# A change to a kernel

A Trainium2 kernel in Tile. Each change is traced through the code before it is run; then its result is given, and at the end why.

## The inputs

From the reference program:

~~~python
D_MODEL = 1024
BATCH = 1
SEQ = 256
DEPTH = 2
HEAD_DIM = 64
MOBA_HEADS = 4
DIFF_HEADS = 4
DSA_HEADS = 4
DIFF_V_DIM = 2 * HEAD_DIM
IDX_HEADS = 8
IDX_DIM = 64
MOBA_BLOCK = 256
MOBA_TOPK = 3
DSA_TOPK_MAX = 256
ROPE_THETA = 10000.0
EPS = 1e-6
Q_BLOCK = 128
MOBA_Q_CHUNK = 32
D_FF = -(-8 * D_MODEL // (3 * 256)) * 256
MOBA_W = MOBA_HEADS * HEAD_DIM
DIFF_QK_W = DIFF_HEADS * 2 * HEAD_DIM
DIFF_V_W = DIFF_HEADS * DIFF_V_DIM
DSA_W = DSA_HEADS * HEAD_DIM
IDX_Q_W = IDX_HEADS * IDX_DIM
MIX_W = MOBA_W + DIFF_V_W + DSA_W
IN_COLS = 3 * MOBA_W + 2 * DIFF_QK_W + DIFF_V_W + 3 * DSA_W + IDX_Q_W + IDX_DIM + IDX_HEADS
kernel_name = "hybrid_moba_diff_dsa_block"
_drawn_inputs = setup_inputs
def setup_inputs(seed: int = 0) -> dict:
    key = jax.random.key(seed)
    ks = jax.random.split(key, 12)
    f32 = jnp.float32
    def nrm(k, shape, scale):
        return jax.random.normal(k, shape, f32) * scale
    return {
        "x": nrm(ks[0], (BATCH, SEQ, D_MODEL), 1.0),
        "attn_norm_g": 1.0 + nrm(ks[1], (DEPTH, D_MODEL), 0.05),
        "w_in": nrm(ks[2], (DEPTH, D_MODEL, IN_COLS), D_MODEL ** -0.5),
        "q_norm_g": 1.0 + nrm(ks[3], (DEPTH, 3, HEAD_DIM), 0.05),
        "k_norm_g": 1.0 + nrm(ks[4], (DEPTH, 3, HEAD_DIM), 0.05),
        "diff_lambda": nrm(ks[5], (DEPTH, 4, HEAD_DIM), 0.1),
        "diff_subln_g": 1.0 + nrm(ks[6], (DEPTH, DIFF_V_DIM), 0.05),
        "w_out": nrm(ks[7], (DEPTH, MIX_W, D_MODEL), MIX_W ** -0.5),
        "ffn_norm_g": 1.0 + nrm(ks[8], (DEPTH, D_MODEL), 0.05),
        "w_gate": nrm(ks[9], (DEPTH, D_MODEL, D_FF), D_MODEL ** -0.5),
        "w_up": nrm(ks[10], (DEPTH, D_MODEL, D_FF), D_MODEL ** -0.5),
        "w_down": nrm(ks[11], (DEPTH, D_FF, D_MODEL), D_FF ** -0.5),
    }
def setup_inputs(seed=0):
    import zlib
    import numpy as np
    out = dict(_drawn_inputs(seed))
    spreads = {}
    factors = {}
    for name, (base, spread) in spreads.items():
        noise = np.random.default_rng([zlib.crc32(name.encode()), seed]).standard_normal(out[name].shape)
        drawn = base * np.exp(spread * noise) if base else spread * noise
        out[name] = __import__('jax').numpy.asarray(drawn.astype(out[name].dtype))
    for name, factor in factors.items():
        out[name] = (out[name] * factor).astype(out[name].dtype)
    return out
~~~

## The kernel

This version passes the check below. Lines that stand in the diff are not repeated here, as marked.

~~~python
import math
from contextlib import ExitStack
import concourse.bass as bass
import concourse.tile as tile
from concourse import mybir
from concourse.masks import make_identity
from concourse._compat import with_exitstack
F32 = mybir.dt.float32
F32R = mybir.dt.float32r
AF = mybir.ActivationFunctionType
OP = mybir.AluOpType
AX = mybir.AxisListType
P = 128
D = 1024
KT = D // P
S = 256
NT = S // P
HD = 64
DFF = 2816
FC = 256
NFC = DFF // FC
EPS = 1e-6
NEG = -1.0e30
NEG_IDX = -3.0e38
TOPK = S // 4
# ... lines 26 to 38 stand in the diff
    tc: tile.TileContext,
    x_in: bass.AP,
    attn_norm_g: bass.AP,
    w_in: bass.AP,
    q_norm_g: bass.AP,
    k_norm_g: bass.AP,
    diff_lambda: bass.AP,
    diff_subln_g: bass.AP,
    w_out: bass.AP,
    ffn_norm_g: bass.AP,
    w_gate: bass.AP,
    w_up: bass.AP,
    w_down: bass.AP,
    rope: bass.AP,
    causal: bass.AP,
    out: bass.AP,
):
    nc = tc.nc
    depth = w_in.shape[0]
    x_in = x_in[0]
    out = out[0]
    const = ctx.enter_context(tc.tile_pool(name="const", bufs=1))
    wraw = ctx.enter_context(tc.tile_pool(name="wraw", bufs=3))
    wsplit = ctx.enter_context(tc.tile_pool(name="wsplit", bufs=4))
    act = ctx.enter_context(tc.tile_pool(name="act", bufs=1))
    qk = ctx.enter_context(tc.tile_pool(name="qk", bufs=1))
    tmp = ctx.enter_context(tc.tile_pool(name="tmp", bufs=2))
    ps_acc = ctx.enter_context(tc.tile_pool(name="ps_acc", bufs=4, space=bass.MemoryType.PSUM))
    ps_wk = ctx.enter_context(tc.tile_pool(name="ps_wk", bufs=4, space=bass.MemoryType.PSUM))
    uid = [0]
    def nm(s):
        uid[0] += 1
        return f"{s}_{uid[0]}"
    def acc_bank():
        return ps_acc.tile([P, 512], F32, tag="acc", name=nm("acc"))
    def wk_bank():
        return ps_wk.tile([P, 512], F32, tag="wk", name=nm("wk"))
    xt = [act.tile([P, D], F32, tag=f"x{t}", name=f"x{t}") for t in range(NT)]
    for t in range(NT):
        nc.sync.dma_start(xt[t], x_in[t * P : (t + 1) * P, :])
    ident = const.tile([P, P], F32, tag="ident", name="ident")
    make_identity(nc, ident)
    grows = const.tile([2 * depth * KT + depth, P], F32, tag="grows", name="grows")
    nc.scalar.dma_start(grows[0 : depth * KT, :], attn_norm_g.rearrange("l (k p) -> (l k) p", p=P))
    nc.scalar.dma_start(
        grows[depth * KT : 2 * depth * KT, :], ffn_norm_g.rearrange("l (k p) -> (l k) p", p=P)
    )
    nc.scalar.dma_start(grows[2 * depth * KT :, :], diff_subln_g)
    ropes = const.tile([P, NT, 2, HD], F32, tag="ropes", name="ropes")
    nc.scalar.dma_start(ropes, rope.rearrange("(t p) s d -> p t s d", p=P))
    gqk = const.tile([P, 2, depth * 3 * HD], F32, tag="gqk", name="gqk")
    nc.scalar.dma_start(gqk[:, 0, :], q_norm_g.rearrange("l j d -> (l j d)").partition_broadcast(P))
    nc.scalar.dma_start(gqk[:, 1, :], k_norm_g.rearrange("l j d -> (l j d)").partition_broadcast(P))
    pens = const.tile([P, 2, S], F32, tag="pens", name="pens")
    nc.scalar.dma_start(pens, causal.rearrange("s p k -> p s k"))
    lamb = const.tile([P, depth, 4, HD], F32, tag="lamb", name="lamb")
    nc.scalar.dma_start(
        lamb.rearrange("p l f d -> p (l f d)"),
        diff_lambda.rearrange("l f d -> (l f d)").partition_broadcast(P),
    )
    nhalf = const.tile([P, 8], F32, tag="nhalf", name="nhalf")
    nc.gpsimd.memset(nhalf, -0.5)
    gcol = const.tile([P, 2 * depth * KT + depth], F32, tag="gcol", name="gcol")
    ngr = 2 * depth * KT + depth
    pg = wk_bank()
    nc.tensor.transpose(pg[:, :ngr], grows, ident[:ngr, :ngr])
    nc.vector.tensor_copy(gcol, pg[:, :ngr])
    nlam = const.tile([P, depth], F32, tag="nlam", name="nlam")
    lsum = const.tile([P, 2 * depth], F32, tag="lsum", name="lsum")
    lexp = const.tile([P, 2 * depth], F32, tag="lexp", name="lexp")
    ljunk = const.tile([P, HD], F32, tag="ljunk", name="ljunk")
    for l in range(depth):
        for e in range(2):
            nc.vector.tensor_tensor_reduce(
                ljunk, lamb[:, l, 2 * e, :], lamb[:, l, 2 * e + 1, :], scale=1.0, scalar=0.0,
                op0=OP.mult, op1=OP.add, accum_out=lsum[:, 2 * l + e : 2 * l + e + 1],
            )
    nc.scalar.activation(lexp, lsum, AF.Exp)
    for l in range(depth):
        lam_init = 0.8 - 0.6 * math.exp(-0.3 * l)
        nc.vector.scalar_tensor_tensor(
            nlam[:, l : l + 1], lexp[:, 2 * l + 1 : 2 * l + 2], -lam_init, lexp[:, 2 * l : 2 * l + 1],
            op0=OP.add, op1=OP.subtract,
        )
        c = 2 * depth * KT + l
        nc.vector.tensor_scalar_mul(gcol[:, c : c + 1], gcol[:, c : c + 1], 1.0 - lam_init)
# ... lines 125 to 133 stand in the diff
        n = len(kts) * w
        raw = wraw.tile([P, 2048], F32, tag="raw", name=nm("raw"))
        nc.sync.dma_start(
# ... lines 137 to 147 stand in the diff
            nc.sync.dma_start(
                rv[:, :, s, :],
                w[l, kts[0] * P : (kts[-1] + 1) * P, fc * FC : (fc + 1) * FC].rearrange(
# ... lines 151 to 159 stand in the diff
        nc.tensor.matmul(o, aH[:, kt, tok], wH[:, k, cols], start=start, stop=False)
        nc.tensor.matmul(o, aH[:, kt, tok], wL[:, k, cols], start=False, stop=False)
        nc.tensor.matmul(o, aL[:, kt, tok], wH[:, k, cols], start=False, stop=stop)
    def rsqrt_mean(dst, ssum, n, inv):
        nc.gpsimd.tensor_scalar(dst, ssum, inv, EPS, op0=OP.mult, op1=OP.add)
        nc.gpsimd.tensor_tensor(dst, dst, nhalf[:, :n], op=OP.pow)
    def norm_transpose(g0, hT, t):
        hH, hL = hT
        tok = slice(t * P, (t + 1) * P)
        for half in range(2):
            b = wk_bank().rearrange("p (k q) -> p k q", q=P)
            for j in range(4):
                kt = 4 * half + j
                nc.tensor.transpose(b[:, j, :], xt[t][:, kt * P : (kt + 1) * P], ident)
            xg = tmp.tile([P, 4, P], F32, tag="w2", bufs=4, name=nm("xg"))
            nc.vector.tensor_mul(
                xg, b, gcol[:, g0 + 4 * half : g0 + 4 * half + 4].unsqueeze(2).to_broadcast([P, 4, P])
            )
            ks = slice(4 * half, 4 * half + 4)
            nc.scalar.activation(hH[:, ks, tok], xg, AF.Copy)
            nc.vector.tensor_sub(hL[:, ks, tok], xg, hH[:, ks, tok].bitcast(F32))
        junk = tmp.tile([P, D], F32, tag="junk", name=nm("junk"), bufs=1)
        ss = tmp.tile([P, 1], F32, tag="ss", name=nm("ss"), bufs=4)
        nc.scalar.activation(junk, xt[t], AF.Square, accum_out=ss)
# ... lines 184 to 189 stand in the diff
        gl = gqk[:, :, l * 3 * HD : (l + 1) * 3 * HD].rearrange("p s (j d) -> p s j d", d=HD)
        for t in range(NT):
            for s in range(2):
# ... lines 193 to 227 stand in the diff
                dst, b, rx[t], cv.unsqueeze(1).to_broadcast([P, nh, HD]), op0=OP.mult, op1=OP.mult
            )
            for a, o in ((0, 32), (32, 0)):
                nc.vector.scalar_tensor_tensor(
                    bb[:, :nh, a : a + 32], b[:, :, o : o + 32], rx[t],
                    sv[:, a : a + 32].unsqueeze(1).to_broadcast([P, nh, 32]),
# ... lines 234 to 274 stand in the diff
            nc.vector.tensor_tensor_reduce(
# ... lines 276 to 514 stand in the diff
                nc.vector.scalar_tensor_tensor(
                    ff, b[:, FC : 2 * FC], r2[t], sg, op0=OP.mult, op1=OP.mult
                )
# ... lines 518 to 528 stand in the diff
                cs = slice(512 * hf, 512 * hf + 512)
                nc.vector.tensor_add(xt[t][:, cs], xt[t][:, cs], dacc[t][hf])
                if l == depth - 1:
                    nc.sync.dma_start(out[t * P : (t + 1) * P, cs], xt[t][:, cs])
_INS = [
    "x", "attn_norm_g", "w_in", "q_norm_g", "k_norm_g", "diff_lambda", "diff_subln_g",
    "w_out", "ffn_norm_g", "w_gate", "w_up", "w_down",
]
_OUTS = [((1, 256, 1024), "float32")]
def _tables():
    import numpy as np
    inv = (1.0 / np.power(10000.0, np.arange(0, HD, 2, dtype=np.float64) / HD)).astype(np.float32)
    ang = (np.arange(S, dtype=np.float32)[:, None] * inv[None, :]).astype(np.float64)
    c, s = np.cos(ang), np.sin(ang)
    rope = np.stack(
        [np.concatenate([c, c], 1), np.concatenate([-s, s], 1)], axis=1
    ).astype(np.float32)
    blk = np.tril(np.ones((P, P), bool))
    keep = np.concatenate([np.ones((P, P), bool), blk], axis=1)
    causal = np.stack(
        [np.where(keep, 0.0, NEG), np.where(keep, 0.0, NEG_IDX)]
    ).astype(np.float32)
    return {"rope": rope, "causal": causal}
def kernel(**inputs):
    import numpy as _np
    import concourse.bacc as _bacc
    import concourse.tile as _tile
    from concourse import mybir as _mybir
    from concourse.bass_utils import run_bass_kernel_spmd as _run
    nc = _bacc.Bacc("TRN2", target_bir_lowering=False, num_devices=1)
    arrays, args = {}, []
    named = {n: _np.ascontiguousarray(inputs[n]) for n in _INS}
    named.update(_tables())
    for name, a in named.items():
        arrays[f"in_{name}_dram"] = a
        args.append(
            nc.dram_tensor(f"in_{name}_dram", a.shape, _mybir.dt.from_np(a.dtype), kind="ExternalInput").ap()
        )
    for i, (shape, dtype) in enumerate(_OUTS):
        dt = _mybir.dt.from_np(_np.dtype(dtype))
        args.append(nc.dram_tensor(f"out_{i}_dram", shape, dt, kind="ExternalOutput").ap())
    with _tile.TileContext(nc) as tc:
        hybrid_block(tc, *args)
    r = _run(nc, [arrays], core_ids=[0])
    return r.results[0]["out_0_dram"]
~~~

## The check

Each version is built for the chip and then run in the instruction-level simulator with its race detector on. The run must end, and the outputs must be finite and agree with the reference within bounds. A version can fail by a data race, a semaphore race, a deadlock, NaN or inf, wrong values, a read of memory that it has not written, or a refusal by the build. The simulator fills memory that was never written with NaN and refuses most reads of bytes that still belong to an earlier tile. Tile gives a tile its slot at its first write; tiles of one tag take their slots in the order in which the code first writes them, while other ready work may be reordered; a deadlock over slots is found when the kernel is built.

## Change 1, to the kernel above

~~~diff
--- before.py
+++ after.py
@@ -26,13 +26,15 @@
 CHUNKS = {
     "idx": (3200, 3656),
     "sv_iq": (2816, 3200),
-    "sqk": (2304, 2816),
     "dq": (768, 1280),
     "dk": (1280, 1792),
+    "sqk": (2304, 2816),
+    "mqk": (0, 512),
     "dv": (1792, 2304),
-    "mqk": (0, 512),
     "mv": (512, 768),
 }
+OUT_ORDER = [(6, 7), (2, 3), (4, 5), (0, 1)]
+AHEAD = 3
 @with_exitstack
 def hybrid_block(
     ctx: ExitStack,
@@ -125,9 +127,8 @@
     def split(raw, n):
         h = wsplit.tile([P, 2048], F32R, tag="wh", name=nm("wh"))
         lo = wsplit.tile([P, 2048], F32R, tag="wl", name=nm("wl"))
-        with tc.high_priority():
-            nc.scalar.activation(h[:, :n], raw[:, :n], AF.Copy)
-            nc.vector.tensor_sub(lo[:, :n], raw[:, :n], h[:, :n].bitcast(F32))
+        nc.scalar.activation(h[:, :n], raw[:, :n], AF.Copy)
+        nc.vector.tensor_sub(lo[:, :n], raw[:, :n], h[:, :n].bitcast(F32))
         return h, lo
     def load_cols(src, kts, c0, c1):
         w = c1 - c0
@@ -137,11 +138,9 @@
             raw[:, :n].rearrange("p (k c) -> p k c", c=w),
             src[kts[0] * P : (kts[-1] + 1) * P, c0:c1].rearrange("(k p) c -> p k c", p=P),
         )
-        h, lo = split(raw, n)
-        v = lambda t: t[:, :n].rearrange("p (k c) -> p k c", c=w)
-        return v(h), v(lo)
+        return tuple(v[:, :n].rearrange("p (k c) -> p k c", c=w) for v in split(raw, n))
     def load_gu(l, fc, kts):
-        n = len(kts) * 512
+        n = len(kts) * 2 * FC
         raw = wraw.tile([P, 2048], F32, tag="raw", name=nm("raw"))
         rv = raw[:, :n].rearrange("p (k s c) -> p k s c", s=2, c=FC)
         for s, w in enumerate((w_gate, w_up)):
@@ -151,9 +150,44 @@
                     "(k p) c -> p k c", p=P
                 ),
             )
-        h, lo = split(raw, n)
-        v = lambda t: t[:, :n].rearrange("p (k c) -> p k c", c=512)
-        return v(h), v(lo)
+        return tuple(v[:, :n].rearrange("p (k c) -> p k c", c=2 * FC) for v in split(raw, n))
+    lo4, hi4 = [0, 1, 2, 3], [4, 5, 6, 7]
+    plan = []
+    for l in range(depth):
+        for name, (c0, c1) in CHUNKS.items():
+            for kts in ([lo4, hi4] if c1 - c0 > 256 else [lo4 + hi4]):
+                plan.append(((l, name, kts[0]), load_cols, (w_in[l], kts, c0, c1)))
+        for kts in OUT_ORDER:
+            plan.append(((l, "out", kts[0]), load_cols, (w_out[l], kts, 0, D)))
+        for fc in range(NFC + 1):
+            if fc < NFC:
+                for kts in (lo4, hi4):
+                    plan.append(((l, "gu", fc, kts[0]), load_gu, (l, fc, kts)))
+            if fc > 0:
+                plan.append(
+                    ((l, "down", fc - 1), load_cols, (w_down[l], [2 * fc - 2, 2 * fc - 1], 0, D))
+                )
+    where = {key: n for n, (key, _, _) in enumerate(plan)}
+    loaded = {}
+    issued = [0]
+    def weight(*key):
+        n = where[key]
+        while issued[0] < min(len(plan), n + 1 + AHEAD):
+            k, fn, args = plan[issued[0]]
+            loaded[k] = fn(*args)
+            issued[0] += 1
+        return loaded.pop(key)
+    side = []
+    def pump(n):
+        while n > 0 and side:
+            try:
+                next(side[0])
+                n -= 1
+            except StopIteration:
+                side.pop(0)
+    def drain():
+        while side:
+            pump(1)
     def mm3(o, aT, kt, tok, w, k, cols, start, stop):
         aH, aL = aT
         wH, wL = w
@@ -184,6 +218,16 @@
         r = tmp.tile([P, 1], F32, tag="rx", name=nm("rx"), bufs=4)
         rsqrt_mean(r, ss, 1, 1.0 / D)
         return r
+    def heads(ap):
+        return ap.rearrange("p (h d) -> p h d", d=HD)
+    def kspan(t):
+        return P * (t + 1)
+    def toks(t):
+        return slice(t * P, (t + 1) * P)
+    def causal_pen(t):
+        return pens[:, 0, S - kspan(t) :]
+    def bcast(ap, n):
+        return ap.unsqueeze(2).to_broadcast([P, ap.shape[1], n])
     for l in range(depth):
         rc = qk.tile([P, NT, 6, HD], F32, tag="rc", name=nm("rc"))
         rs = qk.tile([P, NT, 6, HD], F32, tag="rs", name=nm("rs"))
@@ -193,35 +237,35 @@
                 js = slice(3 * s, 3 * s + 3)
                 cc = ropes[:, t, 0, :].unsqueeze(1).to_broadcast([P, 3, HD])
                 nc.gpsimd.tensor_tensor(rc[:, t, js, :], gl[:, s], cc, op=OP.mult)
-                for e in range(2):
-                    a, b = (0, 32) if e == 0 else (32, 0)
+                for a, b in ((0, 32), (32, 0)):
                     sn = ropes[:, t, 1, a : a + 32].unsqueeze(1).to_broadcast([P, 3, 32])
                     nc.gpsimd.tensor_tensor(
                         rs[:, t, js, a : a + 32], gl[:, s, :, b : b + 32], sn, op=OP.mult
                     )
-        hH = act.tile([P, KT, S], F32R, tag="hH", name=nm("hH"))
-        hL = act.tile([P, KT, S], F32R, tag="hL", name=nm("hL"))
-        hT = (hH, hL)
-        mH = act.tile([P, KT, S], F32R, tag="mH", name=nm("mH"))
-        mL = act.tile([P, KT, S], F32R, tag="mL", name=nm("mL"))
+        hT = tuple(act.tile([P, KT, S], F32R, tag=f"h{e}", name=nm("h")) for e in "HL")
+        mT = tuple(act.tile([P, KT, S], F32R, tag=f"m{e}", name=nm("m")) for e in "HL")
+        mH, mL = mT
         rx = [norm_transpose(l * KT, hT, t) for t in range(NT)]
-        def project(name):
+        def project(name, post, pumps, t_outer=False):
             c0, c1 = CHUNKS[name]
             w = c1 - c0
-            if w <= 256:
-                units = [(load_cols(w_in[l], list(range(8)), c0, c1), range(8))]
-            else:
-                units = [
-                    (load_cols(w_in[l], [0, 1, 2, 3], c0, c1), range(0, 4)),
-                    (load_cols(w_in[l], [4, 5, 6, 7], c0, c1), range(4, 8)),
-                ]
-            for t in range(NT):
-                b = acc_bank()
-                tok = slice(t * P, (t + 1) * P)
-                for wt, kts in units:
-                    for k, kt in enumerate(kts):
-                        mm3(b[:, :w], hT, kt, tok, wt, k, slice(0, w), kt == 0, kt == KT - 1)
-                yield t, b
+            nk = 4 if w > 256 else 8
+            banks = [acc_bank() for _ in range(NT)]
+            units = {}
+            steps = [(u, t) for u in range(0, KT, nk) for t in range(NT)]
+            if t_outer:
+                steps.sort(key=lambda v: v[1])
+            for u, t in steps:
+                if u not in units:
+                    units[u] = weight(l, name, u)
+                for k in range(nk):
+                    mm3(
+                        banks[t][:, :w], hT, u + k, toks(t), units[u], k, slice(0, w),
+                        u + k == 0, u + k == KT - 1,
+                    )
+                if u + nk == KT:
+                    post(t, banks[t])
+                pump(pumps)
         def rope_apply(b, nh, t, cv, sv, dst):
             bb = tmp.tile([P, 8, HD], F32, tag="w2", bufs=4, name=nm("ropeb"))
             nc.vector.scalar_tensor_tensor(
@@ -234,41 +278,25 @@
                     op0=OP.mult, op1=OP.mult,
                 )
             nc.vector.tensor_add(dst, dst, bb[:, :nh, :])
-        def head_rstd(b, nh, t):
+        def head_rstd(b, n, t, dst):
             sq = tmp.tile([P, 8, HD], F32, tag="w2", bufs=4, name=nm("sq"))
-            nc.scalar.activation(sq[:, :nh, :], b, AF.Square, scale=rx[t])
+            nc.scalar.activation(sq[:, :n, :], b, AF.Square, scale=rx[t])
             ss = tmp.tile([P, 8], F32, tag="ssh", name=nm("ssh"), bufs=4)
-            nc.vector.tensor_reduce(ss[:, :nh], sq[:, :nh, :], axis=AX.X, op=OP.add)
-            return ss
-        def transpose_pairs(src, npair, dstT, t):
+            nc.vector.tensor_reduce(ss[:, :n], sq[:, :n, :], axis=AX.X, op=OP.add)
+            rsqrt_mean(dst, ss[:, :n], n, 1.0 / HD)
+        def transpose_pairs(src, dstTs, t):
             b = wk_bank().rearrange("p (k q) -> p k q", q=P)
-            for j in range(npair):
+            n = src.shape[1] // 2
+            for j in range(n):
                 nc.tensor.transpose(b[:, j, :], src[:, 2 * j : 2 * j + 2, :], ident)
-            nc.scalar.activation(dstT[:, :, t * P : (t + 1) * P], b[:, :npair, :], AF.Copy)
-        def do_q(b, nh, t, j, dstT, key):
-            ss = head_rstd(b, nh, t)
-            rq = qk.tile([P, 8], F32, tag=f"rq_{key}{t}", name=nm("rq"))
-            rsqrt_mean(rq[:, :nh], ss[:, :nh], nh, 1.0 / HD)
-            nc.gpsimd.tensor_scalar_mul(rq[:, :nh], rq[:, :nh], -(HD ** -0.5))
-            q = tmp.tile([P, 8, HD], F32, tag="qr", name=nm("qr"))
-            rope_apply(b, nh, t, rc[:, t, j], rs[:, t, j], q[:, :nh, :])
-            transpose_pairs(q, nh // 2, dstT, t)
-            return rq
-        def do_k(b, nh, t, j, dstT):
-            ss = head_rstd(b, nh, t)
-            rk = tmp.tile([P, 8], F32, tag="rk", name=nm("rk"), bufs=4)
-            rsqrt_mean(rk[:, :nh], ss[:, :nh], nh, 1.0 / HD)
-            k = tmp.tile([P, 8, HD], F32, tag="qr", name=nm("kr"))
-            rope_apply(b, nh, t, rc[:, t, 3 + j], rs[:, t, 3 + j], k[:, :nh, :])
-            nc.vector.tensor_mul(
-                k[:, :nh, :], k[:, :nh, :], rk[:, :nh].unsqueeze(2).to_broadcast([P, nh, HD])
-            )
-            transpose_pairs(k, nh // 2, dstT, t)
-        def heads(ap):
-            return ap.rearrange("p (h d) -> p h d", d=HD)
-        def kspan(t):
-            return P * (t + 1)
-        def softmax_exp(sc, t, pen, nrq, key):
+            at = 0
+            for dst in dstTs:
+                m = dst.shape[1]
+                nc.scalar.activation(dst[:, :, toks(t)], b[:, at : at + m, :], AF.Copy)
+                at += m
+        def neg_scale(rq, n):
+            nc.gpsimd.tensor_scalar_mul(rq[:, :n], rq[:, :n], -(HD ** -0.5))
+        def softmax_exp(sc, t, pen, nrq, se):
             n = kspan(t)
             sm = tmp.tile([P, S], F32, tag="sm", name=nm("sm"))
             mn = tmp.tile([P, 1], F32, tag="mn", name=nm("mn"), bufs=8)
@@ -276,239 +304,265 @@
                 sm[:, :n], sc, pen, scale=nrq, scalar=3.0e38, op0=OP.add, op1=OP.min, accum_out=mn
             )
             p = tmp.tile([P, S], F32, tag="p", name=nm("p"), bufs=4)
-            se = tmp.tile([P, 1], F32, tag="se", name=nm("se"), bufs=8)
             nc.scalar.activation(p[:, :n], sm[:, :n], AF.Exp, bias=mn, scale=-1.0, accum_out=se)
-            ri = tmp.tile([P, 1], F32, tag="ri", name=nm("ri"), bufs=8)
-            nc.vector.reciprocal(ri, se)
-            return p, ri
-        def score(qT, kT, pair, e, t, b, off):
+            return p
+        def score(qT, kT, pair, e, t, b):
             n = kspan(t)
             rows = slice(HD * e, HD * e + HD)
+            o = b[:, t * P : t * P + n]
             nc.tensor.matmul(
-                b[:, off : off + n], qT[rows, pair, t * P : (t + 1) * P], kT[rows, pair, :n],
-                start=True, stop=True,
+                o, qT[rows, pair, toks(t)], kT[rows, pair, :n], start=True, stop=True
             )
-            return b[:, off : off + n]
-        def probs_T(ps, key, bufs):
+            return o
+        def probs_T(ps):
             b = wk_bank()
             nc.tensor.transpose(b[:, 0:P], ps[0][:, 0:P], ident)
             nc.tensor.transpose(b[:, P : 2 * P], ps[1][:, 0:P], ident)
             nc.tensor.transpose(b[:, 2 * P : 3 * P], ps[1][:, P : 2 * P], ident)
-            pT = tmp.tile([P, 3 * P], F32, tag=f"pT", name=nm("pT"), bufs=4)
+            pT = tmp.tile([P, 3 * P], F32, tag="pT", name=nm("pT"), bufs=6)
             nc.scalar.activation(pT, b[:, : 3 * P], AF.Copy)
             return pT
-        def plain_head(qT, kT, h, rqs, pen_of):
-            pair, e = h // 2, h % 2
-            ps = []
-            b = wk_bank()
+        def pv(o, pT, v, cols, t):
+            nc.tensor.matmul(o, pT[:, toks(t)], v[0][:, cols], start=True, stop=t == 0)
+            if t == 1:
+                nc.tensor.matmul(o, pT[:, 2 * P : 3 * P], v[1][:, cols], start=False, stop=True)
+        def plain_heads(qT, kT, rqs, pen_of, key):
+            se = [qk.tile([P, 4], F32, tag=f"se{t}", name=nm("se"), bufs=2) for t in range(NT)]
+            pTs = []
+            for h in range(4):
+                b = wk_bank()
+                ps = []
+                for t in range(NT):
+                    sc = score(qT, kT, h // 2, h % 2, t, b)
+                    ps.append(
+                        softmax_exp(sc, t, pen_of(t), rqs[t][:, h : h + 1], se[t][:, h : h + 1])
+                    )
+                yield
+                pTs.append(probs_T(ps))
+                yield
             for t in range(NT):
-                sc = score(qT, kT, pair, e, t, b, t * P)
-                p, ri = softmax_exp(sc, t, pen_of(t), rqs[t][:, h : h + 1], "p")
-                nc.vector.tensor_scalar_mul(p[:, : kspan(t)], p[:, : kspan(t)], ri)
-                ps.append(p)
-            return probs_T(ps, "p", 4)
-        def plain_pv(pTs, v, pair, kt):
-            b = wk_bank()
-            for e in range(2):
-                rows = slice(HD * e, HD * e + HD)
-                cols = slice((2 * pair + e) * HD, (2 * pair + e + 1) * HD)
-                pT = pTs[e]
-                nc.tensor.matmul(b[rows, 0:S], v[0][:, cols], pT[:, 0:S], start=True, stop=False)
-                nc.tensor.matmul(
-                    b[rows, P:S], v[1][:, cols], pT[:, S : S + P], start=False, stop=True
+                nc.vector.reciprocal(se[t], se[t])
+            result[key] = (pTs, se)
+        def plain_pv(key, v, kt0):
+            pTs, ri = result[key]
+            for t in range(NT):
+                b = wk_bank()
+                for h in range(4):
+                    pv(b[:, h * HD : (h + 1) * HD], pTs[h], v, slice(h * HD, (h + 1) * HD), t)
+                on = tmp.tile([P, 4, HD], F32, tag="on", name=nm("on"))
+                nc.vector.tensor_mul(on, heads(b[:, :256]), bcast(ri[t], HD))
+                yield
+                b2 = wk_bank().rearrange("p (k q) -> p k q", q=P)
+                for j in range(2):
+                    nc.tensor.transpose(b2[:, j, :], on[:, 2 * j : 2 * j + 2, :], ident)
+                ks = slice(kt0, kt0 + 2)
+                nc.scalar.activation(mH[:, ks, toks(t)], b2[:, :2, :], AF.Copy)
+                nc.vector.tensor_sub(
+                    mL[:, ks, toks(t)], b2[:, :2, :], mH[:, ks, toks(t)].bitcast(F32)
                 )
-            nc.scalar.activation(mH[:, kt, :], b[:, 0:S], AF.Copy)
-            nc.vector.tensor_sub(mL[:, kt, :], b[:, 0:S], mH[:, kt, :].bitcast(F32))
-        causal_pen = lambda t: pens[:, 0, S - kspan(t) :] if t == 0 else pens[:, 0, :]
+                yield
+        result = {}
         iqT = qk.tile([P, 4, S], F32, tag="T4", bufs=2, name=nm("iqT"))
-        ikT = qk.tile([P, S], F32, tag="ikT", name=nm("ikT"))
-        iws = []
-        ones_c = lambda t: ropes[:, t, 0]
-        ones_s = lambda t: ropes[:, t, 1]
-        for t, b in project("idx"):
+        ikT = qk.tile([P, 1, S], F32, tag="ikT", name=nm("ikT"))
+        iws, sv, mv, dv, dpen = {}, {}, {}, {}, {}
+        def post_idx(t, b):
             q = tmp.tile([P, 8, HD], F32, tag="qr", name=nm("iqr"))
-            rope_apply(heads(b[:, 0:448]), 7, t, ones_c(t), ones_s(t), q[:, 0:7, :])
-            iw = qk.tile([P, 8], F32, tag=f"iw{t}", name=nm("iw"))
-            nc.vector.tensor_scalar(iw, b[:, 448:456], rx[t], 8.0 ** -0.5, op0=OP.mult, op1=OP.mult)
-            iws.append(iw)
+            rope_apply(heads(b[:, 0:448]), 7, t, ropes[:, t, 0], ropes[:, t, 1], q[:, 0:7, :])
+            iws[t] = qk.tile([P, 8], F32, tag=f"iw{t}", name=nm("iw"))
+            nc.vector.tensor_scalar(
+                iws[t], b[:, 448:456], rx[t], 8.0 ** -0.5, op0=OP.mult, op1=OP.mult
+            )
             nc.vector.tensor_copy(q[:, 7, :], q[:, 6, :])
-            wb = wk_bank().rearrange("p (k q) -> p k q", q=P)
-            for j in range(4):
-                nc.tensor.transpose(wb[:, j, :], q[:, 2 * j : 2 * j + 2, :], ident)
-            tok = slice(t * P, (t + 1) * P)
-            nc.scalar.activation(iqT[:, 1:4, tok], wb[:, 0:3, :], AF.Copy)
-            nc.scalar.activation(ikT[:, tok], wb[:, 3, :], AF.Copy)
-        sv = []
-        for t, b in project("sv_iq"):
-            v = qk.tile([P, 256], F32, tag=f"sv{t}", name=nm("sv"))
-            nc.scalar.activation(v, b[:, 0:256], AF.Copy, scale=rx[t])
-            sv.append(v)
+            transpose_pairs(q, [iqT[:, 1:4, :], ikT], t)
+        def post_sv_iq(t, b):
+            sv[t] = qk.tile([P, 256], F32, tag=f"sv{t}", name=nm("sv"))
+            nc.scalar.activation(sv[t], b[:, 0:256], AF.Copy, scale=rx[t])
             q = tmp.tile([P, 8, HD], F32, tag="qr", name=nm("iqr"))
-            rope_apply(heads(b[:, 256:384]), 2, t, ones_c(t), ones_s(t), q[:, 0:2, :])
-            transpose_pairs(q, 1, iqT[:, 0:1, :], t)
-        dpen = []
-        for t in range(NT):
+            rope_apply(heads(b[:, 256:384]), 2, t, ropes[:, t, 0], ropes[:, t, 1], q[:, 0:2, :])
+            transpose_pairs(q[:, 0:2, :], [iqT[:, 0:1, :]], t)
+        def indexer(t):
             n = kspan(t)
             sco = qk.tile([P, S], F32, tag=f"sco{t}", name=nm("sco"))
             per = 512 // n
-            groups = [[e + 2 * (g * per + i) for i in range(per)] for g in range(4 // per) for e in range(2)]
-            for hs in groups:
-                b = wk_bank()
-                for i, h in enumerate(hs):
-                    rows = slice(HD * (h % 2), HD * (h % 2) + HD)
-                    nc.tensor.matmul(
-                        b[:, i * n : (i + 1) * n], iqT[rows, h // 2, t * P : (t + 1) * P],
-                        ikT[rows, :n], start=True, stop=True,
-                    )
-                rl = tmp.tile([P, 512], F32, tag="w2", bufs=4, name=nm("rl"))
-                nc.scalar.activation(rl, b, AF.Relu, scale=HD ** -0.5)
-                for i, h in enumerate(hs):
-                    prev = sco[:, :n] if h else (pens[:, 1, S - n :] if t == 0 else pens[:, 1, :])
-                    nc.vector.scalar_tensor_tensor(
-                        sco[:, :n], rl[:, i * n : (i + 1) * n], iws[t][:, h : h + 1], prev,
-                        op0=OP.mult, op1=OP.add,
-                    )
+            first = True
+            for g in range(4 // per):
+                for e in range(2):
+                    hs = [e + 2 * (g * per + i) for i in range(per)]
+                    rows = slice(HD * e, HD * e + HD)
+                    b = wk_bank()
+                    for i, h in enumerate(hs):
+                        nc.tensor.matmul(
+                            b[:, i * n : (i + 1) * n], iqT[rows, h // 2, toks(t)], ikT[rows, 0, :n],
+                            start=True, stop=True,
+                        )
+                    rl = tmp.tile([P, 512], F32, tag="w2", bufs=4, name=nm("rl"))
+                    nc.scalar.activation(rl, b, AF.Relu, scale=HD ** -0.5)
+                    for i, h in enumerate(hs):
+                        nc.vector.scalar_tensor_tensor(
+                            sco[:, :n], rl[:, i * n : (i + 1) * n], iws[t][:, h : h + 1],
+                            pens[:, 1, S - n :] if first else sco[:, :n],
+                            op0=OP.mult, op1=OP.add,
+                        )
+                        first = False
+                    yield
             for _ in range(TOPK // 8):
                 m8 = tmp.tile([P, 8], F32, tag="m8", name=nm("m8"))
                 nc.vector.max(m8, sco[:, :n])
                 nc.vector.match_replace(sco[:, :n], m8, sco[:, :n], NEG_IDX)
-            pen = sco
-            nc.vector.tensor_scalar(pen[:, :n], sco[:, :n], -1.0e38, NEG, op0=OP.is_gt, op1=OP.mult)
-            nc.vector.tensor_add(pen[:, :n], pen[:, :n], causal_pen(t))
-            dpen.append(pen)
-        sqT = qk.tile([P, 2, S], F32, tag="qT2", name=nm("sqT"))
-        skT = qk.tile([P, 2, S], F32, tag="kT2", name=nm("skT"))
-        rq = []
-        for t, b in project("sqk"):
-            rq.append(do_q(heads(b[:, 0:256]), 4, t, 2, sqT, "s"))
-            do_k(heads(b[:, 256:512]), 4, t, 2, skT)
+                yield
+            nc.vector.tensor_scalar(sco[:, :n], sco[:, :n], -1.0e38, NEG, op0=OP.is_gt, op1=OP.mult)
+            nc.vector.tensor_add(sco[:, :n], sco[:, :n], causal_pen(t))
+            dpen[t] = sco[:, :n]
         dqT = qk.tile([P, 4, S], F32, tag="T4", bufs=2, name=nm("dqT"))
         dkT = qk.tile([P, 4, S], F32, tag="T4", bufs=2, name=nm("dkT"))
-        rqd = [do_q(heads(b), 8, t, 1, dqT, "d") for t, b in project("dq")]
-        for pair in range(2):
-            pTs = [
-                plain_head(sqT, skT, 2 * pair + e, rq, lambda t: dpen[t][:, : kspan(t)])
-                for e in range(2)
-            ]
-            plain_pv(pTs, sv, pair, 6 + pair)
-        for t, b in project("dk"):
-            do_k(heads(b), 8, t, 1, dkT)
-        aTs = []
-        for h in range(4):
-            a = []
-            bs = [wk_bank() for _ in range(2)]
+        rqd, rqs, rqm = {}, {}, {}
+        def post_dq(t, b):
+            rqd[t] = qk.tile([P, 8], F32, tag=f"rqd{t}", name=nm("rqd"))
+            head_rstd(heads(b), 8, t, rqd[t])
+            neg_scale(rqd[t], 8)
+            q = tmp.tile([P, 8, HD], F32, tag="qr", name=nm("qr"))
+            rope_apply(heads(b), 8, t, rc[:, t, 1], rs[:, t, 1], q)
+            transpose_pairs(q, [dqT], t)
+        def post_dk(t, b):
+            rk = tmp.tile([P, 8], F32, tag="rk", name=nm("rk"), bufs=4)
+            head_rstd(heads(b), 8, t, rk)
+            k = tmp.tile([P, 8, HD], F32, tag="qr", name=nm("kr"))
+            rope_apply(heads(b), 8, t, rc[:, t, 4], rs[:, t, 4], k)
+            nc.vector.tensor_mul(k, k, bcast(rk, HD))
+            transpose_pairs(k, [dkT], t)
+        def diff_heads():
+            aTs = []
+            for h in range(4):
+                bs = [wk_bank() for _ in range(2)]
+                a = []
+                for t in range(NT):
+                    n = kspan(t)
+                    se = tmp.tile([P, 2], F32, tag="sed", name=nm("sed"), bufs=8)
+                    p1, p2 = [
+                        softmax_exp(
+                            score(dqT, dkT, h, e, t, bs[e]), t, causal_pen(t),
+                            rqd[t][:, 2 * h + e : 2 * h + e + 1], se[:, e : e + 1],
+                        )
+                        for e in range(2)
+                    ]
+                    nc.vector.reciprocal(se, se)
+                    nc.vector.tensor_mul(se[:, 1:2], se[:, 1:2], nlam[:, l : l + 1])
+                    nc.vector.tensor_scalar_mul(p1[:, :n], p1[:, :n], se[:, 0:1])
+                    nc.vector.scalar_tensor_tensor(
+                        p1[:, :n], p2[:, :n], se[:, 1:2], p1[:, :n], op0=OP.mult, op1=OP.add
+                    )
+                    a.append(p1)
+                    yield
+                aTs.append(probs_T(a))
+                yield
+            result["diff"] = aTs
+        def post_dv(t, b):
+            dv[t] = qk.tile([P, 512], F32, tag=f"dv{t}", name=nm("dv"))
+            nc.scalar.activation(dv[t], b, AF.Copy, scale=rx[t])
+        subg = gcol[:, 2 * depth * KT + l : 2 * depth * KT + l + 1]
+        def diff_pv():
+            aTs = result["diff"]
             for t in range(NT):
-                n = kspan(t)
-                es = []
-                for e in range(2):
-                    sc = score(dqT, dkT, h, e, t, bs[e], t * P)
-                    es.append(
-                        softmax_exp(sc, t, causal_pen(t), rqd[t][:, 2 * h + e : 2 * h + e + 1], "d")
-                    )
-                (p1, r1), (p2, r2) = es
-                nr2 = tmp.tile([P, 1], F32, tag="nr2", name=nm("nr2"), bufs=8)
-                nc.vector.tensor_mul(nr2, r2, nlam[:, l : l + 1])
-                nc.vector.tensor_scalar_mul(p1[:, :n], p1[:, :n], r1)
+                b = wk_bank().rearrange("p (h d) -> p h d", d=P)
+                for h in range(4):
+                    pv(b[:, h, :], aTs[h], dv, slice(h * P, (h + 1) * P), t)
+                sq = tmp.tile([P, 4, P], F32, tag="w2", bufs=4, name=nm("sqd"))
+                nc.scalar.activation(sq, b, AF.Square)
+                ss = tmp.tile([P, 8], F32, tag="ssh", name=nm("ssd"), bufs=4)
+                nc.vector.tensor_reduce(ss[:, :4], sq, axis=AX.X, op=OP.add)
+                ro = tmp.tile([P, 8], F32, tag="rk", name=nm("ro"), bufs=4)
+                rsqrt_mean(ro[:, :4], ss[:, :4], 4, 1.0 / P)
+                on = tmp.tile([P, 4, P], F32, tag="qr", name=nm("ond"))
+                nc.vector.tensor_mul(on, b, bcast(ro[:, :4], P))
+                yield
+                b2 = wk_bank().rearrange("p (h d) -> p h d", d=P)
+                for h in range(4):
+                    nc.tensor.transpose(b2[:, h, :], on[:, h, :], ident)
+                nc.scalar.activation(mH[:, 2:6, toks(t)], b2, AF.Copy, scale=subg)
                 nc.vector.scalar_tensor_tensor(
-                    p1[:, :n], p2[:, :n], nr2, p1[:, :n], op0=OP.mult, op1=OP.add
+                    mL[:, 2:6, toks(t)], b2, subg, mH[:, 2:6, toks(t)].bitcast(F32),
+                    op0=OP.mult, op1=OP.subtract,
                 )
-                a.append(p1)
-            aTs.append(probs_T(a, "d", 4))
-        dv = []
-        for t, b in project("dv"):
-            v = qk.tile([P, 512], F32, tag=f"dv{t}", name=nm("dv"))
-            nc.scalar.activation(v, b, AF.Copy, scale=rx[t])
-            dv.append(v)
-        subg = gcol[:, 2 * depth * KT + l : 2 * depth * KT + l + 1]
-        for t in range(NT):
-            b = wk_bank().rearrange("p (h d) -> p h d", d=P)
-            for h in range(4):
-                nc.tensor.matmul(
-                    b[:, h, :], aTs[h][:, t * P : (t + 1) * P], dv[0][:, h * P : (h + 1) * P],
-                    start=True, stop=t == 0,
-                )
-                if t == 1:
-                    nc.tensor.matmul(
-                        b[:, h, :], aTs[h][:, 2 * P : 3 * P], dv[1][:, h * P : (h + 1) * P],
-                        start=False, stop=True,
-                    )
-            sq = tmp.tile([P, 4, P], F32, tag="w2", bufs=4, name=nm("sqd"))
-            nc.scalar.activation(sq, b, AF.Square)
-            ss = tmp.tile([P, 8], F32, tag="ssh", name=nm("ssd"), bufs=4)
-            nc.vector.tensor_reduce(ss[:, :4], sq, axis=AX.X, op=OP.add)
-            ro = tmp.tile([P, 8], F32, tag="rk", name=nm("ro"), bufs=4)
-            rsqrt_mean(ro[:, :4], ss[:, :4], 4, 1.0 / P)
-            on = tmp.tile([P, 4, P], F32, tag="qr", name=nm("on"))
-            nc.vector.tensor_mul(on, b, ro[:, :4].unsqueeze(2).to_broadcast([P, 4, P]))
-            b2 = wk_bank().rearrange("p (h d) -> p h d", d=P)
-            for h in range(4):
-                nc.tensor.transpose(b2[:, h, :], on[:, h, :], ident)
-            tok = slice(t * P, (t + 1) * P)
-            nc.scalar.activation(mH[:, 2:6, tok], b2, AF.Copy, scale=subg)
-            nc.vector.scalar_tensor_tensor(
-                mL[:, 2:6, tok], b2, subg, mH[:, 2:6, tok].bitcast(F32),
-                op0=OP.mult, op1=OP.subtract,
-            )
-        mqT = qk.tile([P, 2, S], F32, tag="qT2", name=nm("mqT"))
-        mkT = qk.tile([P, 2, S], F32, tag="kT2", name=nm("mkT"))
-        rqm = []
-        for t, b in project("mqk"):
-            rqm.append(do_q(heads(b[:, 0:256]), 4, t, 0, mqT, "m"))
-            do_k(heads(b[:, 256:512]), 4, t, 0, mkT)
-        pTm = [plain_head(mqT, mkT, h, rqm, causal_pen) for h in range(4)]
-        mv = []
-        for t, b in project("mv"):
-            v = qk.tile([P, 256], F32, tag=f"sv{t}", name=nm("mv"))
-            nc.scalar.activation(v, b[:, 0:256], AF.Copy, scale=rx[t])
-            mv.append(v)
-        for pair in range(2):
-            plain_pv(pTm[2 * pair : 2 * pair + 2], mv, pair, pair)
+                yield
+        def post_qk(j, rq, qT, kT):
+            def post(t, b):
+                r8 = qk.tile([P, 8], F32, tag=f"r8{j}{t}", name=nm("r8"))
+                head_rstd(heads(b), 8, t, r8)
+                q = tmp.tile([P, 8, HD], F32, tag="qr", name=nm("qkr"))
+                rope_apply(heads(b[:, 0:256]), 4, t, rc[:, t, j], rs[:, t, j], q[:, 0:4])
+                rope_apply(heads(b[:, 256:512]), 4, t, rc[:, t, 3 + j], rs[:, t, 3 + j], q[:, 4:8])
+                nc.vector.tensor_mul(q[:, 4:8], q[:, 4:8], bcast(r8[:, 4:8], HD))
+                neg_scale(r8, 4)
+                rq[t] = r8
+                transpose_pairs(q, [qT, kT], t)
+            return post
+        sqT, skT = [qk.tile([P, 2, S], F32, tag=f"{c}T2", name=nm("sT")) for c in "qk"]
+        def post_mv(t, b):
+            mv[t] = qk.tile([P, 256], F32, tag=f"mv{t}", name=nm("mv"))
+            nc.scalar.activation(mv[t], b[:, 0:256], AF.Copy, scale=rx[t])
+        project("idx", post_idx, 0, True)
+        project("sv_iq", post_sv_iq, 0)
+        side += [indexer(0), indexer(1)]
+        project("dq", post_dq, 4)
+        project("dk", post_dk, 4)
+        side.append(diff_heads())
+        project("sqk", post_qk(2, rqs, sqT, skT), 3)
+        drain()
+        side.append(plain_heads(sqT, skT, rqs, lambda t: dpen[t], "dsa"))
+        mqT, mkT = [qk.tile([P, 2, S], F32, tag=f"{c}T2", name=nm("mT")) for c in "qk"]
+        project("mqk", post_qk(0, rqm, mqT, mkT), 2)
+        drain()
+        side += [plain_pv("dsa", sv, 6), plain_heads(mqT, mkT, rqm, causal_pen, "moba")]
+        project("dv", post_dv, 4)
+        drain()
+        side.append(diff_pv())
+        project("mv", post_mv, 4)
+        drain()
+        side.append(plain_pv("moba", mv, 0))
         banks = [[acc_bank() for _ in range(2)] for _ in range(NT)]
-        order = [(6, 7), (2, 3), (4, 5), (0, 1)]
-        units = [load_cols(w_out[l], list(k), 0, D) for k in order]
+        units = {}
         for part in ((0, 1), (2, 3)):
             for t in range(NT):
-                tok = slice(t * P, (t + 1) * P)
                 for u in part:
-                    for k, kt in enumerate(order[u]):
+                    if u not in units:
+                        units[u] = weight(l, "out", OUT_ORDER[u][0])
+                    for k, kt in enumerate(OUT_ORDER[u]):
                         for hf in range(2):
                             mm3(
-                                banks[t][hf], (mH, mL), kt, tok, units[u], k,
+                                banks[t][hf], mT, kt, toks(t), units[u], k,
                                 slice(512 * hf, 512 * hf + 512),
                                 u == 0 and k == 0, u == 3 and k == 1,
                             )
+                    pump(2)
         for t in range(NT):
             for hf in range(2):
                 cs = slice(512 * hf, 512 * hf + 512)
                 nc.vector.tensor_add(xt[t][:, cs], xt[t][:, cs], banks[t][hf])
-        h2H = act.tile([P, KT, S], F32R, tag="hH", name=nm("h2H"))
-        h2L = act.tile([P, KT, S], F32R, tag="hL", name=nm("h2L"))
-        h2T = (h2H, h2L)
+        h2T = tuple(act.tile([P, KT, S], F32R, tag=f"h{e}", name=nm("h2")) for e in "HL")
         r2 = [norm_transpose((depth + l) * KT, h2T, t) for t in range(NT)]
         dacc = [[None, None], [None, None]]
-        def down(fc, hTs, wd):
+        def down(fc, fT):
+            wd = weight(l, "down", fc)
             for t in range(NT):
                 for k in range(2):
                     for hf in range(2):
                         if dacc[t][hf] is None:
                             dacc[t][hf] = acc_bank()
                         mm3(
-                            dacc[t][hf], hTs, k, slice(t * P, (t + 1) * P), wd, k,
-                            slice(512 * hf, 512 * hf + 512),
+                            dacc[t][hf], fT, k, toks(t), wd, k, slice(512 * hf, 512 * hf + 512),
                             fc == 0 and k == 0, fc == NFC - 1 and k == 1,
                         )
         pending = None
         for fc in range(NFC):
-            units = [load_gu(l, fc, [0, 1, 2, 3]), load_gu(l, fc, [4, 5, 6, 7])]
-            fT = qk.tile([P, 4, S], F32R, tag="T4", name=nm("fT"), bufs=2)
-            fH, fL = fT[:, 0:2, :], fT[:, 2:4, :]
+            units = [weight(l, "gu", fc, kts[0]) for kts in (lo4, hi4)]
+            f4 = qk.tile([P, 4, S], F32R, tag="T4", name=nm("fT"), bufs=2)
+            fH, fL = f4[:, 0:2, :], f4[:, 2:4, :]
             for t in range(NT):
-                tok = slice(t * P, (t + 1) * P)
                 b = wk_bank()
                 for u, wt in enumerate(units):
                     for k in range(4):
                         kt = 4 * u + k
-                        mm3(b, h2T, kt, tok, wt, k, slice(0, 512), kt == 0, kt == KT - 1)
+                        mm3(b, h2T, kt, toks(t), wt, k, slice(0, 512), kt == 0, kt == KT - 1)
                 sg = tmp.tile([P, FC], F32, tag="sm", name=nm("sg"))
                 nc.scalar.activation(sg, b[:, 0:FC], AF.Silu, scale=r2[t])
                 ff = tmp.tile([P, FC], F32, tag="p", name=nm("ff"), bufs=4)
@@ -518,11 +572,11 @@
                 bt = wk_bank().rearrange("p (k q) -> p k q", q=P)
                 for k in range(2):
                     nc.tensor.transpose(bt[:, k, :], ff[:, k * P : (k + 1) * P], ident)
-                nc.scalar.activation(fH[:, :, tok], bt[:, 0:2, :], AF.Copy)
-                nc.vector.tensor_sub(fL[:, :, tok], bt[:, 0:2, :], fH[:, :, tok].bitcast(F32))
+                nc.scalar.activation(fH[:, :, toks(t)], bt[:, 0:2, :], AF.Copy)
+                nc.vector.tensor_sub(fL[:, :, toks(t)], bt[:, 0:2, :], fH[:, :, toks(t)].bitcast(F32))
             if pending is not None:
                 down(*pending)
-            pending = (fc, (fH, fL), load_cols(w_down[l], [2 * fc, 2 * fc + 1], 0, D))
+            pending = (fc, (fH, fL))
         down(*pending)
         for t in range(NT):
             for hf in range(2):
~~~

### Trace

1. The diff, in order.
   - `CHUNKS` is reordered; `OUT_ORDER` and `AHEAD = 3` are added.
   - `split` loses `high_priority`. `plan`/`weight` prefetch into tags `raw` (3 slots), `wh` and `wl` (4 each).
   - `side`/`pump`/`drain` interleave generators with the projections.
   - `project` now takes both `acc` banks up front and calls `post`.
   - `softmax_exp` writes its sum into a caller's column. `pT` gets `bufs=6`. Normalisation moves to after the value product, with new tag `on`.
   - The order of heads and value products changes, with new tags `mv{t}`, `r8{j}{t}`, `se{t}`, `sed`.
   - Output and feed-forward weights go through `weight`.

2. Do plan keys match the requests? The plan order is idx, sv_iq, dq, dk, sqk, mqk, dv, mv, and the `project` calls run in that same order. Widths above 256 give keys 0 and 4, and `mv` gives only 0; `nk = 4 if w > 256 else 8` requests exactly those. The output keys are 6, 2, 4, 0. Feed-forward entries run gu0 a/b, gu1 a/b, down0, gu2 a/b, ..., down10, and the loop requests gu(fc) and then down(fc-1). Rows `[2 * fc - 2, 2 * fc - 1]` are those of down(fc-1). All keys match.

3. Can prefetch lock the four weight slots? In idx with `t_outer`, the steps are (0,0), (4,0), (0,1), (4,1). `weight` for chunk 1 emits chunk 4, which wants chunk 0's slot, while step (0,1) still reads chunk 0. Those matmuls need chunk 0, `hT` and `banks[1]`, nothing from chunk 4, so other ready work passes the blocked split and frees the slot. In the output stage the fifth chunk waits for `u=0` at t=1, again independent of it. For fc, chunk n+4 waits for chunk n's matmuls. Raw chunk n+4 waits only for split n+1. No cycle here.

4. `T4` has two slots for iqT, dqT, dkT. Is iqT finished before dkT is written? `indexer(0)` yields 2 + 8 = 10 times, and `indexer(1)` reads iqT in its first 4 steps. Project dq pumps 4 × 4 = 16, that is 10 and 6. All iqT reads are therefore emitted before `post_dk`.

5. Space is close, so bytes per partition: const 9760; `wraw` 24576; `wsplit` 65536; act 40960. For qk: rc/rs 6144, T4 8192, ikT 1024, values 8192, sco 2048, qT2/kT2 4096, small 384, giving 30080. For tmp: w2 8192, junk 4096, qr 4096, sm 2048, p 4096, pT 9216, on 2048, small 1088, giving 34880. The sum is 205792, against about 208 KiB usable as the Trainium skill's SBUF page states it. It fits. PSUM is 4 + 4 banks, all eight.

6. Accumulation flags in `pv`: several heads share a bank, each at disjoint columns. At t=1 each head runs start=True and then start=False before the next head starts. The Trainium skill's PSUM page says a first matmul clears the bank's written bits but not the data; here the earlier head is complete by then, so nothing is lost. `pT[:, toks(1)]` is columns 128:256 (keys 0-127) and columns 256:384 pair with `v[1]`. The algebra holds.

7. How many `pT` tiles are live at once? Every probability transpose goes through `pT = tmp.tile([P, 3 * P], F32, tag="pT", name=nm("pT"), bufs=6)`. Name them in first-write order.
   - `side.append(diff_heads())`, sqk, `drain()` write d0-d3. They stay in `result["diff"]`, and their only readers are in `diff_pv`.
   - `plain_heads(sqT, ..., "dsa")`, mqk, `drain()` write s0-s3. Their readers are in `plain_pv("dsa")`.
   - `side += [plain_pv("dsa", sv, 6), plain_heads(..., "moba")]`, dv, `drain()` read s0-s3 and write m0-m3.
   - Only then does `side.append(diff_pv())` read d0-d3.

   Four d tiles plus four s tiles must be live together before `plain_pv("dsa")` can finish. That is 8 tiles against 6 slots: d0-d3, s0, s1 take all six, and s2 needs one freed.

8. Could reordering free one? Take s0: its last reader is `plain_pv("dsa")` at t=1, writing a new `wk` tile. First writes in tag `wk` keep code order, and before that tile stands `b2` of t=0. `b2` is transposed from `on`, which reads all four heads' columns of `b`, and head 2 is a matmul on s2. So s0 waits for s2, and s1 likewise.

9. Take d0: its readers in `diff_pv` also write `wk` tiles that stand after that same `b2`, so d0 waits for s2 too; d1-d3 are alike. Does this rest on tag order alone? The `wk` slots close it as well: the banks of the s2, s3 and m0-m3 transposes each wait for the ACT copy into a blocked `pT`, six banks against four slots, all before `diff_pv`'s bank. The cycle is s2 → slot of d or s0/s1 → `wk` tile after `b2` → `on` → s2.

10. Was the earlier code subject to this? It used four `pT` slots, but the DSA pairs were consumed by `plain_pv` right after each two, before the diff heads; four diff tiles were then read before the moba heads. Its peak was four, so the count there agrees with its constant.

11. Remaining places, briefly. The moba `plain_pv` has four yields; part (0,1) pumps 2 after each unit, so both token tiles are emitted before `u=3` reads kt 0 and 1. `se{t}` has two slots for the dsa and moba generations. `drain` runs each generator to StopIteration, so `result[...]` is set before use. `p` with four slots holds two p1 and a pair's p2. The new vector multiply `on` has one PSUM tensor input, and `se` is in SBUF, which is legal.

12. Weighing: keys, space, accumulation and weight slots close. The `pT` shortage holds on every schedule in layer 0, since no reader of the six held tiles can run before s2 is written. A deadlock over slots is expected, found while the kernel is built.

Verdict before the run: it deadlocks (chance of passing: 3 in 100).

### Result

The version deadlocked.

~~~text
DeadlockException: Deadlock detected!
Tile pT_278_1116 (needed by I-1117, InstActivation from kernel.py::323) is waiting for a slot of tag 'pT' of pool 'tmp' (bufs=6); all of that tag's slots are held by pT_161_756, pT_179_810, pT_207_897, pT_232_978, pT_250_1021, pT_259_1052.
Tile wh_379_1495 (needed by I-1497, InstActivation from kernel.py::130) is waiting for a slot of tag 'wh' of pool 'wsplit' (bufs=4); all of that tag's slots are held by wh_298_1182, wh_327_1280, wh_352_1356, wh_373_1464.
Tile raw_406_1667 (needed by I-1668, InstDMACopy from kernel.py::147) is waiting for a slot of tag 'raw' of pool 'wraw' (bufs=3); all of that tag's slots are held by raw_378_1492, raw_384_1551, raw_387_1570.
If the tiles on a line above must be live at the same time, raise bufs= for their tag or give some of them another tag.
  line 624, in kernel: with _tile.TileContext(nc) as tc:
~~~

## Trying a fix

Step 7 found this fault. On the message's first line, pT_278_1116 is s2; pT_161_756 to pT_232_978 are d0-d3, and pT_250_1021 and pT_259_1052 are s0 and s1. Eight tiles must coexist, so eight slots keep the chosen order. The wh and raw waits only follow.

~~~diff
--- before.py
+++ after.py
@@ -320,5 +320,5 @@
             nc.tensor.transpose(b[:, P : 2 * P], ps[1][:, 0:P], ident)
             nc.tensor.transpose(b[:, 2 * P : 3 * P], ps[1][:, P : 2 * P], ident)
-            pT = tmp.tile([P, 3 * P], F32, tag="pT", name=nm("pT"), bufs=6)
+            pT = tmp.tile([P, 3 * P], F32, tag="pT", name=nm("pT"), bufs=8)
             nc.scalar.activation(pT, b[:, : 3 * P], AF.Copy)
             return pT
~~~

Eight slots hold d0-d3 and s0-s3. The moba tiles then take the slots of s0-s3 once `plain_pv("dsa")` has read them, and layer 1 reuses slots whose readers stand earlier. Two more slots cost 3072 bytes per partition: 205792 becomes 208864, against about 212,800. The margin of about 4,000 makes space a small risk; a later fault hidden by this one, in layer 1 or in the values, is the main one. Chance of passing: 89 in 100.

The patched version passed the check.

The run confirms that eight slots end the deadlock and that no later fault was hidden behind it; the `wh` and `raw` tags needed no edit. It does not check the total of 208864 bytes beyond showing that the build fits, and the patched version was not run on a chip. The patch cures the fault and keeps the new order, for 3072 more bytes per partition. Running `dv` and `diff_pv` before the DSA heads would also lower the peak, but would give up that order.

## Why change 1 failed

The rule that decides the case is the one the check states: tiles of one tag are first written in code order. A slot therefore comes free only if the last reader of its tile can run without the tile that is waiting. Here the last readers of all six held tiles need `wk` tiles that stand behind `b2`, and so behind the blocked tile.

Before the change, each pair of DSA tiles was consumed by `plain_pv` before the next pair, and the diff tiles were read before the moba heads began, so four slots were enough.

On a chip. The build stops while the instructions are being ordered, so no program exists and nothing reaches a chip.

The trace in hindsight. The forecast was right, with the right cause. Step 7 decided it by the count of live tiles, and steps 8 and 9 showed why no slot frees.

Step 9 is false in a side argument: "the s2, s3 and m0-m3 transposes each wait for the ACT copy", "six banks against four slots". The m0-m3 banks come after the `b2` of `plain_pv("dsa")`, so they are never first written. Only two of those banks, s2's and s3's, can wait on that copy. The `b2` ordering already suffices.

Step 12 overstates it with "no reader of the six held tiles can run before s2 is written". In `plain_pv("dsa")` at t=0 the matmuls of heads 0 and 1 read s0 and s1 and write `b`, which stands before `b2`, so they do not need s2. It is the last readers, as step 8 says for s0, that cannot run.

The byte total 205792 in step 5 recounts correctly. The patched version settles the doubts about prefetch depth, `T4`, `se` and space for this check.

To carry over. When a change moves the consumers of a shared-tag tile behind another producer of that tag, list the first writes and last reads in emission order. Then compare the peak number live with `bufs`, and check whether any last read can run before the blocked write.
